# A change to a kernel

A Trainium2 kernel in Tile for eight cores. Each change is traced through the code before it is run; then its result is given, and at the end why.

## The inputs

From the reference program:

~~~python
D_MODEL = 1024
BATCH = 1
SEQ = 512
DEPTH = 2
POOL_WIDTH = 256
POOL_GROUPS = 4
POOL_GROUP_DIM = POOL_WIDTH // POOL_GROUPS
POOL_WINDOWS = (2, 4, 8, 16)
ATTN_HEADS = 4
ATTN_QK_DIM = 64
ATTN_V_DIM = 2 * ATTN_QK_DIM
ATTN_QK_WIDTH = ATTN_HEADS * 2 * ATTN_QK_DIM
ATTN_WIDTH = ATTN_HEADS * ATTN_V_DIM
Q_BLOCK = 128
LRU_WIDTH = 256
LRU_BLOCKS = 4
LRU_BLOCK_DIM = LRU_WIDTH // LRU_BLOCKS
LRU_CONV_WIDTH = 4
LRU_C = 8.0
LRU_DIRECTIONS = 2
N_BRANCH = 3
D_FF = 2816
NORM_EPS = 1e-6
SUBLN_EPS = 1e-5
IN_SPLITS = (POOL_WIDTH, ATTN_QK_WIDTH, ATTN_QK_WIDTH, ATTN_WIDTH, LRU_WIDTH, LRU_WIDTH, N_BRANCH * D_MODEL)
IN_WIDTH = 256 + 512 + 512 + 512 + 256 + 256 + 3 * 1024
kernel_name = "hybrid_pool_diffattn_rglru_encoder"
_first_inputs = setup_float32
_narrow_inputs = setup_float32
~~~

The reference program's inputs, by name, type and shape, before any split over the cores:

~~~text
x: bfloat16 [1, 512, 1024]
ffn1_norm: bfloat16 [2, 1024]
ffn1_w_in: bfloat16 [2, 1024, 5632]
ffn1_w_out: bfloat16 [2, 2816, 1024]
mix_norm: bfloat16 [2, 1024]
w_in: bfloat16 [2, 1024, 5376]
pool_w: bfloat16 [2, 4, 64, 64]
pool_scale: bfloat16 [2, 256]
attn_lambda: bfloat16 [2, 4, 64]
attn_subln: bfloat16 [2, 128]
lru_conv_w: bfloat16 [2, 4, 256]
lru_conv_b: bfloat16 [2, 256]
lru_w_a: bfloat16 [2, 2, 4, 64, 64]
lru_b_a: bfloat16 [2, 2, 256]
lru_w_x: bfloat16 [2, 2, 4, 64, 64]
lru_b_x: bfloat16 [2, 2, 256]
lru_lambda: bfloat16 [2, 2, 256]
w_branch_pool: bfloat16 [2, 256, 1024]
w_branch_attn: bfloat16 [2, 512, 1024]
w_branch_lru: bfloat16 [2, 256, 1024]
merge_bias: bfloat16 [2, 3, 1024]
w_out: bfloat16 [2, 1024, 1024]
ffn2_norm: bfloat16 [2, 1024]
ffn2_w_in: bfloat16 [2, 1024, 5632]
ffn2_w_out: bfloat16 [2, 2816, 1024]
final_norm: bfloat16 [1024]
~~~

## The kernel

This version passes the check below. Parts that the changes do not touch are left out, as marked.

~~~python
import math
import numpy as np
import concourse.bass as bass
from concourse import mybir
AF = mybir.ActivationFunctionType
OP = mybir.AluOpType
AX = mybir.AxisListType
BF = mybir.dt.bfloat16
F32 = mybir.dt.float32
I32 = mybir.dt.int32
GROUPS = [list(range(8))]
ALL8 = ("core_a", "core_b", "hbm")
PAIR4 = ("core_a", "core_b")
D, S, F, L = 1024, 512, 2816, 2
# ... lines 15 to 33 left out
def _consts():
# ... lines 35 to 49 left out
    sel = np.zeros((2, 64, 128), np.float32)
# ... lines 51 to 56 left out
    ident = np.eye(128, dtype=np.float32)
    fold = np.zeros((64, 32), np.float32)
    for i in range(32):
        fold[i, i] = 0.5
        fold[32 + i, i] = 0.5
    qm = np.zeros((2, 128, 2), np.float32)
# ... lines 63 to 65 left out
def kernel(tc, ins, outs):
# ... lines 67 to 72 left out
    sel_d = nc.inline_tensor(sel_np.astype(ml_dtypes.bfloat16), name="conv_sel")
    ident_d = nc.inline_tensor(ident_np.astype(ml_dtypes.bfloat16), name="ident_c")
    fold_d = nc.inline_tensor(fold_np.astype(ml_dtypes.bfloat16), name="fold_c")
    qm_d = nc.inline_tensor(qm_np, name="query_mask")
    pid = nc.sync.snap(nc.sync.partition_id())
    hid = nc.sync.snap(pid // 2)
    par = nc.sync.snap(pid % 2)
# ... lines 80 to 88 left out
    ):
        def pst(shape=(128, 512), dt=F32, name="ps"):
            return pp.tile(list(shape), dt, name=name, tag="ps")
        def dma(o, i, eng=None):
            return (eng or nc.sync).dma_start(out=o, in_=i)
        def gated(anchor, fns):
            for k, fn in enumerate(fns):
                r = fn()
                if k == 0 and anchor is not None:
                    tc.add_manual_dep(
                        r.ins, anchor.ins.name,
                        mybir.DependencyInfo(mybir.DependencyClass.Sync, mybir.DependencyReason.DATA),
                        reason="paced load")
# ... lines 102 to 116 left out
        def mix_loads(l):
# ... lines 118 to 135 left out
            gate = [lambda b=b: dma(wg[:, :, b, :], w[:, :, bass.ds(pid * 128 + 2304 + 1024 * b, 128)])
                    for b in range(3)]
            branch = [lambda h=h: dma(bl[64 * h + 32:64 * h + 64],
                                      ins["w_branch_lru"][l].rearrange("(t p) d -> p t d", p=32))
                      for h in range(2)]
            branch.append(lambda: dma(ba[:], ins["w_branch_attn"][l].rearrange("(t p) d -> p t d", p=128)))
            branch.append(lambda: dma(wom[:], ins["w_out"][l]))
            return proj, gate, branch
        xrow = wp.tile([64, D], BF, name="xrow")
        for h in range(2):
            dma(xrow[32 * h:32 * h + 32, :], ins["x"][0, bass.ds(pid * 32 + 256 * h, 32), :])
        ident = wp.tile([128, 128], BF, name="ident")
        dma(ident[:], ident_d[:, :], nc.scalar)
        gr = wp.tile([16, 128], BF, name="gr")
        gr2 = wp.tile([40, 128], BF, name="gr2")
        dma(gr[0:16], ins["ffn1_norm"].rearrange("l (t p) -> (l t) p", p=128), nc.scalar)
        ones = wp.tile([128, 128], BF, name="ones")
        nc.vector.memset(ones[:], 1.0 / D)
        pr = wp.tile([32, 128], BF, name="pr")
        nc.vector.memset(pr[:], 0.0)
        epst = wp.tile([128, 1], F32, name="epst")
        nc.vector.memset(epst[:], 1e-5)
        epsn = wp.tile([128, 1], F32, name="epsn")
        nc.vector.memset(epsn[:], 1e-6)
        dmy = wp.tile([128, 1], F32, name="dmy")
        lamr = wp.tile([64, 2], BF, name="lamr")
        with nc.allow_non_contiguous_dma(reason="one column a layer"):
            dma(lamr[:], ins["lru_lambda"].rearrange("l a b -> (a b) l"), nc.scalar)
        al = wp.tile([128, 2, 4, 64], BF, name="al")
# ... lines 165 to 195 stand in the diff
            lambda: dma(bias[:], bias_d[bass.ds(pid, 1)].rearrange("o p t s -> (o p) t s")),
            lambda: dma(band[:], band_d[bass.ds(hid, 1)].rearrange("o p t s -> (o p) t s")),
        ]
        def newton_rsqrt(v, n, tag, iters=2):
            y = ap.tile([128, n], F32, name=f"ny{tag}", tag=f"ny{tag}")
            t = ap.tile([128, n], F32, name=f"nt{tag}", tag=f"nt{tag}")
            nc.vector.tensor_scalar(y[:].bitcast(I32), v.bitcast(I32), -0.5, float(0x5F3759DF),
                                    op0=OP.mult, op1=OP.add)
            yield
            for _ in range(iters):
                nc.vector.tensor_tensor(t[:], y[:], y[:], op=OP.mult)
                yield
                nc.vector.scalar_tensor_tensor(t[:], t[:], -0.5, v, op0=OP.mult, op1=OP.mult)
                yield
                nc.vector.scalar_tensor_tensor(y[:], t[:], 1.5, y[:], op0=OP.add, op1=OP.mult)
                yield
            return y
        GOFF = {("f1", 0): 0, ("f1", 1): 8, ("mx", 0): 16, ("mx", 1): 24, ("f2", 0): 32, ("f2", 1): 40,
                ("fin", 0): 48}
        gains = wp.tile([128, 56], F32, name="gains")
        last = {}
# ... lines 217 to 230 left out
        def send_x(cc, s, gt, k, xg):
            inc = cc.remote_dma_broadcast_einops(gt[0][k][:], xg[:].rearrange("p t i -> p (t i)"),
                                                 remote_sem=cc.sems[s + k], repeat="R p f -> S p R f")
# ... lines 234 to 253 left out
        def send_p(cc, s, r, sa, k):
            inc = cc.remote_dma_broadcast_einops(r[k][:], sa[k][:].rearrange("p s t i -> p s (t i)"),
                                                 remote_sem=cc.sems[s + k], rearrange="R p S f -> S p R f")
# ... lines 257 to 267 left out
        def post(h, r, x, gkey, res, cc=None, s=0, gt=None, quick=False, closing=None):
# ... lines 269 to 330 left out
            else:
                send_r(cc, s, gt, y[:])
                res["g"] = G(gt)
            if ctx:
                ctx.__exit__(None, None, None)
            yield "R"
        def steps(*fns):
            for f in fns:
                f()
                yield
        def table(fn):
            nc.scalar.activation(dmy[:], epst[:], fn)
        def warm(n):
            ps = pst()
            for _ in range(n):
                nc.tensor.matmul(ps[:, :128], lhsT=ones[:], rhs=ones[:], start=True, stop=True)
        def until(gen, label):
            for v in gen:
                if v == label:
                    return
        def weave(p, q):
            live = [p, q]
            while live:
                for z in list(live):
                    try:
# ... lines 356 to 362 stand in the diff
                for t in range(8):
                    last["mm"] = nc.tensor.matmul(ps[:n, :256], lhsT=wi[:, t, u, o:o + n], rhs=g[t],
                                                  start=(t == 0), stop=(t == 7))
            def act(ft, n, pg, pu):
                gt = ap.tile([128, 256], F32, name="gt", tag="gt")
                nc.vector.tensor_tensor(gt[:n], pg[:n, :256], g.rs[:n], op=OP.mult)
                sg = ap.tile([128, 256], F32, name="sg", tag="sg")
                nc.scalar.activation(sg[:n], gt[:n], AF.Silu)
                ut = ap.tile([128, 256], F32, name="ut", tag="ut")
                nc.vector.tensor_tensor(ut[:n], pu[:n, :256], g.rs[:n], op=OP.mult)
                yield
                nc.vector.tensor_tensor(hT[:n, ft], sg[:n], ut[:n], op=OP.mult)
                yield
            p0 = pst(), pst()
            mm(p0[0], 0, 0, 128)
            mm(p0[1], 1, 0, 128)
            yield
            a0 = act(0, 128, *p0)
            next(a0)
            p1 = pst(), pst()
            mm(p1[0], 0, 128, 128)
            mm(p1[1], 1, 128, 128)
            yield
            run(a0)
            a1 = act(1, 128, *p1)
            next(a1)
            p2 = pst(), pst()
            mm(p2[0], 0, 256, 96)
            yield
# ... lines 392 to 398 stand in the diff
                for ft in range(2):
                    for dp in range(4):
                        for j in range(2):
                            dt = 2 * dp + j
# ... lines 403 to 408 stand in the diff
                        nc.tensor.matmul(po[dp][:, 256 * j:256 * j + 256],
                                         lhsT=wo[:96, 2, 128 * dt:128 * dt + 128], rhs=hT[:96, 2],
                                         start=False, stop=True, skip_group_check=True)
                    evac(sa, po[dp], dp, 0.5)
                    if dp % 2:
                        send_p(cc, 0, r, sa, dp // 2)
            res["r"] = r
            yield
        LAM0 = [0.8 - 0.6 * math.exp(-0.3 * l) for l in range(L)]
        P = {}
        PV = {}
        def prep_tables():
            t = [wp.tile([64, 2], F32, name=f"sp{i}") for i in range(8)]
            nc.vector.tensor_scalar(t[0][:], lamr[:], -1.0, None, op0=OP.mult)
            nc.vector.tensor_tensor(t[1][:], t[0][:], lamr[:], op=OP.min)
            nc.scalar.activation(t[2][:], t[1][:], AF.Exp)
            yield
            lpr = mp.tile([128, 4, 64], F32, name="lpr")
            sm = mp.tile([128, 4], F32, name="lsm")
# ... lines 428 to 430 left out
            nc.vector.tensor_scalar(t[3][:], t[2][:], 1.0, None, op0=OP.add)
            nc.vector.tensor_reduce(sm[:], lpr[:], axis=AX.X, op=OP.add)
            ex = wp.tile([128, 4], F32, name="lex")
            nc.scalar.activation(ex[:], sm[:], AF.Exp)
            nc.scalar.activation(t[4][:], t[3][:], AF.Ln)
            table(AF.Silu)
            PV.update(t=t, ex=ex)
            yield
        def prep_params():
            pt = pst((128, 32), BF, "pt")
            nc.tensor.transpose(pt[:], pr[:], ident[:32, :32])
            pv = wp.tile([128, 32], F32, name="pv")
# ... lines 443 to 449 stand in the diff
            for l in range(L):
                pq = mp.tile([64, 8, 96], BF, name=f"pwT{l}")
                nc.gpsimd.memset(pq[:, :, 32:64], 0.0)
                pwT.append(pq)
# ... lines 454 to 461 stand in the diff
            for l in range(L):
                pt2 = pst((64, 4, 64), BF, "pt2")
                for g in range(4):
                    nc.tensor.transpose(pt2[:, g], pw[:, l, g], ident[:64, :64])
# ... lines 466 to 516 stand in the diff
                    ps = pst()
                    for r in range(4):
                        nc.tensor.matmul(ps[0:96, 128 * r:128 * r + 128], lhsT=pwT[l][:, 4 * q + r, :],
                                         rhs=bps[l][:, 2 * q + r // 2], start=True, stop=True)
                    nc.scalar.activation(wpl[0:96, 4 * q:4 * q + 4],
                                         ps[0:96].rearrange("p (r d) -> p r d", r=4), AF.Copy)
                P[l] = dict(nlam=nlam[:, l:l + 1], sp=[sc[:, i, l:l + 1] for i in range(2)],
                            br=hb[0:64, 12 + l:13 + l], bi=hb[64:128, 12 + l:13 + l],
                            mb=[hb[:, 24 + 3 * l + b:25 + 3 * l + b] for b in range(3)],
                            sub=sub[:, l:l + 1], dg=dg[:, 4 * l:4 * l + 4], cb=cb[:, l:l + 1], wpl=wpl,
                            lw=lw[64:128, l].rearrange("p a b -> p (a b)"))
        def mixer(l, g0, x, r1, res, pace):
            w, p = W["mix", l], P[l]
            g = [g0, None]
            LX = mp.tile([64, 515], BF, name="LX")
            nc.gpsimd.memset(LX[:, 0:2], 0.0)
            nc.gpsimd.memset(LX[:, 514:515], 0.0)
            GL = mp.tile([128, 256], F32, name="GL")
            nc.gpsimd.memset(GL[:], 0.0)
            GG = mp.tile([128, 256], F32, name="GG")
            KT = mp.tile([128, S], BF, name="KT")
            QF = mp.tile([128, 256], BF, name="QF")
            PT = mp.tile([32, S], BF, name="PT")
            VP = mp.tile([128, 4, 160], BF, name="VP")
            TG = mp.tile([128, 3, S], F32, name="TG")
            XF = mp.tile([128, S], BF, name="XF")
            tr = mp.tile([64, S], F32, name="tr")
            ti = mp.tile([64, S], F32, name="ti")
# ... lines 545 to 550 stand in the diff
                    eng.scalar_tensor_tensor(o, i0, 1.0, i1, op0=OP.add, op1=OP.mult)
                else:
                    eng.tensor_scalar(o, i0, 1.0, None, op0=OP.add)
                    eng.tensor_tensor(o, o, i1, op=OP.mult)
            def proj(h, wt):
                ps = pst()
                for t in range(8):
                    last["mm"] = nc.tensor.matmul(ps[:, :256], lhsT=w[wt][:, t, :], rhs=g[h][t],
                                                  start=(t == 0), stop=(t == 7))
                return ps
            def mulr(h, o, ps, a=0, b=128, sc=None):
                if sc is None:
                    nc.vector.tensor_tensor(o, ps[a:b, :256], g[h].rs[a:b], op=OP.mult)
                else:
                    nc.vector.scalar_tensor_tensor(o, ps[a:b, :256], sc, g[h].rs[a:b], op0=OP.mult, op1=OP.mult)
            def lx_evac(h, ps):
                last["lx"] = nc.vector.tensor_tensor(LX[:, 2 + 256 * h:258 + 256 * h], ps[0:64, :256],
                                                     g[h].rs[0:64], op=OP.mult)
            def lp_evac(h, ps):
                mulr(h, GL[64 * h + 32:64 * h + 64, :], ps, 64, 96)
                mulr(h, PT[:, 256 * h:256 * h + 256], ps, 96, 128)
            def vt_evac(h, ps):
# ... lines 573 to 584 stand in the diff
                for t in range(8):
                    nc.tensor.matmul(ps[:, o:o + 256], lhsT=w["wg"][:, t, b, :], rhs=g[h][t],
                                     start=(t == 0), stop=(t == 7))
                return ps
            def gate_mul(h, b, ps, o=0):
                nc.vector.tensor_tensor(TG[:, b, 256 * h:256 * h + 256], ps[:, o:o + 256], g[h].rs, op=OP.mult)
            def gate_act(h, b):
                v = TG[:, b, 256 * h:256 * h + 256]
                nc.scalar.activation(v, v, AF.Tanh, bias=p["mb"][b], scale=0.5)
            U = mp.tile([128, 256], F32, name="gu")
            def gelu_a():
                nc.gpsimd.tensor_tensor(U[:], GL[:], GL[:], op=OP.mult)
                nc.gpsimd.tensor_scalar(U[:], U[:], 0.044715, 1.0, op0=OP.mult, op1=OP.add)
                nc.gpsimd.tensor_tensor(U[:], U[:], GL[:], op=OP.mult)
            def gelu_b():
                nc.scalar.activation(U[:], U[:], AF.Tanh, scale=math.sqrt(2.0 / math.pi))
                add1_mul(nc.gpsimd, GG[:], U[:], GL[:])
            COL = [(0, 255), (255, 512)]
            def conv(k):
                c0, c1 = COL[k]
                ps = pst()
                for j in range(4):
                    nc.tensor.matmul(ps[:, :c1 - c0], lhsT=p["dg"][:, j], rhs=LX[:, c0 + j:c1 + j],
                                     start=(j == 0), stop=(j == 3))
                nc.scalar.activation(XF[:, c0:c1], ps[:, :c1 - c0], AF.Identity, bias=p["cb"])
            def lru_gate(k):
                c0, c1 = COL[k]
                ps = pst()
                nc.tensor.matmul(ps[:, :c1 - c0], lhsT=p["lw"], rhs=XF[64:128, c0:c1], start=True, stop=True)
                nc.scalar.activation(tr[:, c0:c1], ps[0:64, :c1 - c0], AF.Tanh, bias=p["br"], scale=0.5)
                nc.scalar.activation(ti[:, c0:c1], ps[64:128, :c1 - c0], AF.Tanh, bias=p["bi"], scale=0.5)
                nc.scalar.activation(th[:, c0:c1], tr[:, c0:c1], AF.Tanh, bias=p["sp"][1], scale=p["sp"][1])
            def lru_a(k):
                c0, c1 = COL[k]
                nc.scalar.activation(aa[:, c0:c1], tr[:, c0:c1], AF.Exp, bias=p["sp"][0], scale=p["sp"][0])
            def lru_i(k, eng):
                c0, c1 = COL[k]
                add1_mul(eng, ti[:, c0:c1], ti[:, c0:c1], XF[0:64, c0:c1])
            def lru_y(k, eng):
# ... lines 624 to 632 stand in the diff
            def scan_f(k):
                c0, c1 = COL[k]
                nc.vector.tensor_tensor_scan(hs[0:32, c0:c1], aa[0:32, c0:c1], ti[0:32, c0:c1],
                                             0.0 if k == 0 else hs[0:32, c0 - 1:c0], op0=OP.mult, op1=OP.add)
            pres = {}
            po1 = post(1, r1, x[1], ("mx", l), pres)
            pl = proj(0, "wl")
            pace(0)
            lx_evac(0, pl)
            pk = proj(0, "wk")
            pq = proj(0, "wq")
            conv(0)
            until(po1, "A")
# ... lines 646 to 684 stand in the diff
                    ps = pst()
                    nc.tensor.matmul(ps[:], lhsT=QT[64 * m:64 * m + 64, 128 * qt:128 * qt + 128],
                                     rhs=KT[64 * m:64 * m + 64, :], start=True, stop=True)
                    pss[qt, m] = ps
# ... lines 689 to 692 left out
            pv_ = proj(1, "wv")
            def soft(qt, m):
                sc = pss[qt, m]
                mn = mp.tile([128, 1], F32, name=f"mn{qt}{m}")
                nc.vector.tensor_tensor_reduce(sc[:], sc[:], bias[:, qt], -1.0, 1e30, OP.add, OP.min, mn[:])
                e = mp.tile([128, S], BF, name=f"e{qt}{m}")
                su = mp.tile([128, 1], F32, name=f"su{qt}{m}")
                nc.scalar.activation(e[:], sc[:], AF.Exp, bias=mn[:], scale=-1.0, accum_out=su[:])
                Ex[qt, m] = e, su
            def diag(qt, m):
                e, su = Ex[qt, m]
                rc = mp.tile([128, 1], F32, name=f"rc{qt}{m}")
                nc.vector.reciprocal(rc[:], su[:])
                if m == 1:
                    nc.vector.tensor_tensor(rc[:], rc[:], p["nlam"], op=OP.mult)
                d = mp.tile([128, 128], BF, name=f"dgm{qt}{m}")
                nc.vector.tensor_scalar(d[:], ident[:], rc[:], None, op0=OP.mult)
                dgs[qt, m] = d
# ... lines 711 to 730 stand in the diff
                    for m in range(2):
                        nc.tensor.matmul(ps[:, 128 * kt:128 * kt + 128],
                                         lhsT=Ex[qt, m][0][:, 128 * kt:128 * kt + 128], rhs=dgs[qt, m][:],
                                         start=(m == 0), stop=(m == 1))
                wt = ap.tile([128, S], BF, name="wt", tag="wt")
                nc.scalar.activation(wt[:], ps[:], AF.Copy)
                return wt
            oa = mp.tile([128, 2, 128], BF, name="oa")
            vs = mp.tile([128, 2], F32, name="vs")
            pa = None
            drs = []
            def att_v(qt, wt):
                po = pst()
# ... lines 744 to 748 left out
                nc.scalar.activation(vs[:, qt:qt + 1], vs[:, qt:qt + 1], AF.Sqrt, bias=epst[:], scale=1.0 / 128)
                return po
            def att_n(qt, po):
                nc.vector.tensor_copy(oa[:, qt], po[:, :128])
                y = ap.tile([128, 1], F32, name="ry", tag="ry")
                nc.vector.reciprocal(y[:], vs[:, qt:qt + 1])
# ... lines 755 to 766 stand in the diff
            wt1 = att_t(1)
            po0 = att_v(0, wt0)
            pq = pst()
            for h in range(2):
                sts = (0, 1, 2) if h == 0 else (1, 2, 3)
                for i, st in enumerate(sts):
# ... lines 773 to 794 stand in the diff
            g10 = gate(1, 0)
            for k, (dst, sr) in ((1, (ata, AT)), (0, (bla, BL))):
                inc = cc.remote_dma_broadcast_einops(dst[:], sr[:], remote_sem=cc.sems[k],
                                                     repeat="R p f -> S p R f")
                cc.wait_inc(cc.sems[k], inc, acquire=[dst[:]])
            bctx.__exit__(None, None, None)
            pace(2)
            rr, sas = [rtiles(h) for h in range(2)], [srcs(h) for h in range(2)]
            actx = block([t[:] for r in rr for t in r], "c")
# ... lines 804 to 810 stand in the diff
            g12 = gate(1, 2)
            gate_mul(1, 1, g10, 256)
            gate_act(1, 1)
            gate_mul(1, 0, g10)
            gate_act(1, 0)
            gate_mul(1, 2, g12)
            gate_act(1, 2)
            ya = pst()
# ... lines 819 to 822 left out
            ys = [(pst(), pst()) for _ in range(2)]
            for R in range(8):
                for h in range(2):
                    a = 64 * h
                    nc.tensor.matmul(ys[h][0][:, :256], lhsT=p["wpl"][a:a + 32, R], rhs=bla[a:a + 32, R, :],
                                     start=(R == 0), stop=(R == 7))
                    nc.tensor.matmul(ys[h][1][:, :256], lhsT=w["bl"][a + 32:a + 64, R],
                                     rhs=bla[a + 32:a + 64, R, :], start=(R == 0), stop=(R == 7))
            mgs = [ap.tile([128, 3, 256], BF, name="mg", tag="mg") for _ in range(2)]
            def merge_a(h):
                nc.vector.scalar_tensor_tensor(mgs[h][:, 0], TG[:, 1, 256 * h:256 * h + 256], 1.0,
                                               ya[:, 256 * h:256 * h + 256], op0=OP.add, op1=OP.mult)
# ... lines 835 to 854 left out
            q0 = [wom(0, dp) for dp in range(2)]
# ... lines 856 to 863 left out
            res["r"] = rr
        def run(f):
            for _ in f:
                pass
# ... lines 868 to 870 left out
        with block([o for gt in gts for o in outs_of(gt)], "b") as cc:
            pgt = pst((128, 16), BF, "pgt")
            nc.tensor.transpose(pgt[:], gr[0:16], ident[:16, :16])
            nc.vector.tensor_copy(gains[:, 0:16], pgt[:])
            next(pt1)
            pxt = pst((128, 8, 64), BF, "pxt")
            for t in range(8):
                nc.tensor.transpose(pxt[:, t, :], xrow[:, 128 * t:128 * t + 128], ident[:64, :64])
            sq = bp.tile([128, 8, 64], BF, name="sqi")
            for h in range(2):
                for k in range(2):
                    a, b = 4 * k, 4 * k + 4
                    xg = bp.tile([128, 4, 32], BF, name=f"xg{h}{k}", tag=f"xg{h}{k}")
                    last["xg"] = nc.vector.tensor_tensor(xg[:], pxt[:, a:b, 32 * h:32 * h + 32],
                                                         gain_bc(("f1", 0), a, b), op=OP.mult)
# ... lines 886 to 891 stand in the diff
            next(pt1)
            v = ap.tile([128, 64], F32, name="vi")
            nc.vector.tensor_scalar(v[:], ss[:], 1e-6, None, op0=OP.add)
            ng = newton_rsqrt(v[:], 64, "ni")
            try:
                while True:
                    next(ng)
            except StopIteration as e:
                y = e.value
            for h in range(2):
                send_r(cc, 3 * h, gts[h], y[:, 32 * h:32 * h + 32])
# ... lines 903 to 921 stand in the diff
        for l in range(L):
# ... lines 923 to 929 stand in the diff
                r0 = unit(0, g[0], "ffn1", l, pend)
# ... lines 931 to 938 stand in the diff
                    if l == 0:
                        gated(last["mm"], mix[0][1][2:] + const_loads[:1])
                    else:
                        gated(last["mm"], mix[1][2])
                if k == 1:
                    if l == 0:
                        gated(last["lx"], mix[0][2] + ffn_loads("ffn2", 0))
                    else:
                        gated(last["lx"], ffn_loads("ffn2", 1))
            mres = {}
            mixer(l, g[0], x, r1, mres, pace)
            x[1] = mres["x1"]
            q0, q1 = {}, {}
# ... lines 952 to 954 left out
            a = post(0, mres["r"][0], x[0], ("f2", l), q0, cc, 0, gts[0])
            b = post(1, mres["r"][1], x[1], ("f2", l), q1, cc, 3, gts[1], closing=pair)
            until(a, "A")
            until(a, "B")
            warm(10)
            until(a, "S")
            until(a, "R")
            until(b, "B")
            x[0], g[0] = q0["x"], q0["g"]
            if not last_l:
# ... lines 965 to 971 stand in the diff
            q0, q1 = {}, {}
            nk = ("fin", 0) if last_l else ("f1", l + 1)
            r1 = unit(1, g[1], "ffn2", l, post(0, r0, x[0], nk, q0))
            x[0], g[0] = q0["x"], q0.get("g")
            if not last_l:
                gated(last["evac"], mix[1][0])
            pres = q1
            pend = post(1, r1, x[1], nk, q1, quick=last_l)
            if last_l:
                table(AF.Sqrt)
        def finish(h, xn):
            po = pst((128, 2, 128), BF, "po")
            for q in range(4):
                for t in range(2):
                    nc.tensor.transpose(po[32 * q:32 * q + 32, t, :], xn[:, 2 * q + t, :], ident[:],
                                        tile_position=(0, 32 * q))
            ob = mp.tile([128, 256], BF, name=f"ob{h}")
            nc.vector.tensor_copy(ob[:], po[:].rearrange("p t i -> p (t i)"))
            og = mp.tile([128, 8, 256], BF, name=f"og{h}", tag=("bla", "ata")[h])
            exchange(og[:], ob[:], f"s{h}", repeat="R p f -> S p R f")
# ... lines 992 to 995 left out
        finish(0, q0["xn"])
        run(pend)
        finish(1, q1["xn"])
~~~

## The check

Each version is built for the chip and then run in the instruction-level simulator with its race detector on. The run must end, and the outputs must be finite and agree with the reference within bounds. A version can fail by a data race, a semaphore race, a deadlock, NaN or inf, wrong values, a read of memory that it has not written, or a refusal by the build. The simulator fills memory that was never written with NaN and refuses most reads of bytes that still belong to an earlier tile. Tile gives a tile its slot at its first write; tiles of one tag take their slots in the order in which the code first writes them, while other ready work may be reordered; a deadlock over slots is found when the kernel is built. The race detector takes semaphore waits and drains, with what follows from them, as order. Queue order serves between TensorE's matmuls and transposes, except in the row-tile case below; on another engine it does not order a compute instruction's write after an earlier compute instruction's read, whatever the distance. It also counts as data races, when nothing orders them, two engines on one PSUM bank and 32-partition quadrant, reads included; two matmuls from different row tiles of one tiling mode into one bank and quadrant; and two Pool instructions in which different Q7 cores both read or both write the same 16 partitions, the cores being counted from each operand's start partition. A wait on an engine's compute instruction covers its earlier compute instructions. Most reads of SBUF or PSUM bytes last written under another tensor's name are refused, padding included.

## Change 1, to the kernel above

~~~diff
--- before.py
+++ after.py
@@ -165,31 +165,32 @@
         dma(al[:], ins["attn_lambda"][:, :, :].unsqueeze(0).to_broadcast([128, 2, 4, 64]), nc.scalar)
         fw = ffn_loads("ffn1", 0)
         gated(None, fw[:4])
-        dma(pr[0:2], ins["attn_subln"][:, :])
-        dma(pr[2:10, 0:64], ins["lru_conv_w"].rearrange("l j c -> (l j) c"))
-        dma(pr[10:12, 0:64], ins["lru_conv_b"][:, :])
-        dma(pr[12:14, 0:64], ins["lru_b_a"].rearrange("l a b -> l (a b)"))
-        dma(pr[12:14, 64:128], ins["lru_b_x"].rearrange("l a b -> l (a b)"))
-        dma(pr[16:24, 0:64], ins["pool_scale"].rearrange("l (g c) -> (l g) c", g=4))
-        dma(pr[24:30], ins["merge_bias"].rearrange("l b d -> (l b) d"))
         sel = wp.tile([64, 128], BF, name="sel")
         pw = wp.tile([64, 2, 4, 64], BF, name="pw")
         lw = wp.tile([128, 2, 4, 32], BF, name="lw")
         bpr = wp.tile([64, 2, 4, 128], BF, name="bpr")
-        for l in range(L):
-            dma(pw[:, l], ins["pool_w"][l].rearrange("g c d -> c g d"))
-            dma(bpr[:, l], ins["w_branch_pool"][l].rearrange("(g c) d -> c g d", g=4))
-        dma(gr2[0:16], ins["mix_norm"].rearrange("l (t p) -> (l t) p", p=128))
-        dma(gr2[16:32], ins["ffn2_norm"].rearrange("l (t p) -> (l t) p", p=128))
-        dma(gr2[32:40], ins["final_norm"].rearrange("(t p) -> t p", p=128))
-        dma(sel[:], sel_d[bass.ds(par, 1)].rearrange("o c d -> (o c) d"))
         qm = wp.tile([128, 2], F32, name="qm")
-        dma(qm[:], qm_d[bass.ds(par, 1)].rearrange("o p t -> (o p) t"))
         fold = wp.tile([64, 32], BF, name="fold")
-        dma(fold[:], fold_d[:, :])
-        for l in range(L):
-            dma(lw[64:128, l, 0:2, :], ins["lru_w_a"][l, :, 0].rearrange("d c e -> c d e"))
-            dma(lw[64:128, l, 2:4, :], ins["lru_w_x"][l, :, 0].rearrange("d c e -> c d e"))
+        def small_loads():
+            dma(pr[0:2], ins["attn_subln"][:, :])
+            dma(pr[2:10, 0:64], ins["lru_conv_w"].rearrange("l j c -> (l j) c"))
+            dma(pr[10:12, 0:64], ins["lru_conv_b"][:, :])
+            dma(pr[12:14, 0:64], ins["lru_b_a"].rearrange("l a b -> l (a b)"))
+            dma(pr[12:14, 64:128], ins["lru_b_x"].rearrange("l a b -> l (a b)"))
+            dma(pr[16:24, 0:64], ins["pool_scale"].rearrange("l (g c) -> (l g) c", g=4))
+            dma(pr[24:30], ins["merge_bias"].rearrange("l b d -> (l b) d"))
+            for l in range(L):
+                dma(pw[:, l], ins["pool_w"][l].rearrange("g c d -> c g d"))
+                dma(bpr[:, l], ins["w_branch_pool"][l].rearrange("(g c) d -> c g d", g=4))
+            dma(gr2[0:16], ins["mix_norm"].rearrange("l (t p) -> (l t) p", p=128))
+            dma(gr2[16:32], ins["ffn2_norm"].rearrange("l (t p) -> (l t) p", p=128))
+            dma(gr2[32:40], ins["final_norm"].rearrange("(t p) -> t p", p=128))
+            dma(sel[:], sel_d[bass.ds(par, 1)].rearrange("o c d -> (o c) d"))
+            dma(qm[:], qm_d[bass.ds(par, 1)].rearrange("o p t -> (o p) t"))
+            dma(fold[:], fold_d[:, :])
+            for l in range(L):
+                dma(lw[64:128, l, 0:2, :], ins["lru_w_a"][l, :, 0].rearrange("d c e -> c d e"))
+                dma(lw[64:128, l, 2:4, :], ins["lru_w_x"][l, :, 0].rearrange("d c e -> c d e"))
         bias = wp.tile([128, 2, S], mybir.dt.float16, name="bias")
         band = wp.tile([128, 4, S], BF, name="band")
         const_loads = [
@@ -356,7 +357,7 @@
                         next(z)
                     except StopIteration:
                         live.remove(z)
-        def ffn(h, g, key, l, res):
+        def ffn(h, g, key, l, res, mid=None):
             wi, wo = W[key, l]
             hT = ap.tile([128, 3, 256], BF, name=f"hT{h}", tag=f"hT{h}")
             def mm(ps, u, o, n):
@@ -392,7 +393,11 @@
             run(a1)
             mm(p2[1], 1, 256, 96)
             yield
-            run(act(2, 96, *p2))
+            a2 = act(2, 96, *p2)
+            next(a2)
+            yield
+            run(a2)
+            yield
             r, sa = rtiles(h), srcs(h)
             with block([t[:] for t in r], f"s{h}") as cc:
                 po = [pst() for _ in range(4)]
@@ -403,6 +408,8 @@
                             nc.tensor.matmul(po[dp][:, 256 * j:256 * j + 256],
                                              lhsT=wo[:, ft, 128 * dt:128 * dt + 128], rhs=hT[:, ft],
                                              start=(ft == 0 and j == 0), stop=False, skip_group_check=True)
+                if mid:
+                    mid()
                 for dp in range(4):
                     for j in range(2):
                         dt = 2 * dp + j
@@ -443,7 +450,12 @@
             nc.vector.tensor_copy(pv[:], pt[:])
             pvb = wp.tile([128, 2], BF, name="pvb")
             nc.vector.tensor_copy(pvb[:], pt[:, 10:12])
-            PV.update(pv=pv, pvb=pvb)
+            PV.update(pv=pv)
+            pc = pst()
+            nc.tensor.matmul(pc[:, 0:2], lhsT=sel[:], rhs=pvb[0:64, :], start=True, stop=True)
+            cb = wp.tile([128, 2], F32, name="cb")
+            nc.vector.tensor_copy(cb[:], pc[:, 0:2])
+            PV["cb"] = cb
             dg = wp.tile([64, 8, 128], BF, name="dg")
             bps = [mp.tile([64, 4, 128], BF, name=f"bps{l}") for l in range(L)]
             pwT = []
@@ -454,8 +466,37 @@
                 for j in range(4 * l, 4 * l + 4):
                     nc.gpsimd.tensor_scalar(dg[:, j], sel[:], pv[0:64, 2 + j:3 + j], None, op0=OP.mult)
             PV.update(dg=dg, bps=bps, pwT=pwT)
-        def prep_pe():
-            pv, pwT, bps = PV["pv"], PV["pwT"], PV["bps"]
+        def prep_rest():
+            t, ex, pv, pwT, bps, dg, cb = (PV[k] for k in ("t", "ex", "pv", "pwT", "bps", "dg", "cb"))
+            hb = wp.tile([128, 32], F32, name="hb")
+            nc.vector.tensor_scalar(hb[:], pv[:], 0.5, None, op0=OP.mult)
+            for l in range(L):
+                for g in range(4):
+                    c = 16 + 4 * l + g
+                    nc.vector.tensor_scalar(bps[l][:, g], bpr[:, l, g], pv[0:64, c:c + 1], None, op0=OP.mult)
+            sub = wp.tile([128, 2], F32, name="sub")
+            for l in range(L):
+                nc.vector.tensor_scalar(sub[:, l:l + 1], pv[:, l:l + 1], 1.0 - LAM0[l], None, op0=OP.mult)
+            nlam = wp.tile([128, 2], F32, name="nlam")
+            for l in range(L):
+                nc.vector.tensor_tensor(nlam[:, l:l + 1], ex[:, 2 * l + 1:2 * l + 2], ex[:, 2 * l:2 * l + 1],
+                                        op=OP.subtract)
+            for l in range(L):
+                nc.vector.tensor_scalar(nlam[:, l:l + 1], nlam[:, l:l + 1], -LAM0[l], None, op0=OP.add)
+            nc.vector.tensor_scalar(t[5][:], t[3][:], -1.0, None, op0=OP.add)
+            nc.vector.tensor_scalar(t[6][:], t[5][:], 1e-30, None, op0=OP.max)
+            nc.vector.tensor_scalar(t[7][:], t[5][:], 0.0, None, op0=OP.is_equal)
+            nc.vector.reciprocal(t[6][:], t[6][:])
+            nc.vector.tensor_tensor(t[7][:], t[7][:], t[2][:], op=OP.mult)
+            nc.vector.tensor_tensor(t[6][:], t[6][:], t[2][:], op=OP.mult)
+            nc.vector.tensor_scalar(t[0][:], t[0][:], 0.0, None, op0=OP.max)
+            nc.vector.tensor_tensor(t[4][:], t[4][:], t[6][:], op=OP.mult)
+            nc.vector.tensor_tensor(t[4][:], t[4][:], t[7][:], op=OP.max)
+            nc.vector.tensor_tensor(t[4][:], t[4][:], t[0][:], op=OP.add)
+            sc = wp.tile([64, 2, 2], F32, name="spc")
+            for i, k in enumerate((-4.0, 4.0)):
+                nc.vector.tensor_scalar(sc[:, i], t[4][:], k, None, op0=OP.mult)
+            PV.update(hb=hb, sub=sub, nlam=nlam, sc=sc)
             pg2 = pst((128, 40), BF, "pgt2")
             nc.tensor.transpose(pg2[:], gr2[:], ident[:40, :40])
             nc.vector.tensor_copy(gains[:, 16:56], pg2[:])
@@ -466,51 +507,12 @@
                 v = pt2[:].rearrange("p g (c i) -> p (g c) i", c=2)
                 nc.scalar.activation(pwT[l][:, :, 0:32], v, AF.Copy)
                 nc.scalar.activation(pwT[l][:, :, 64:96], v, AF.Copy)
-            pc = pst()
-            nc.tensor.matmul(pc[:, 0:2], lhsT=sel[:], rhs=PV["pvb"][0:64, :], start=True, stop=True)
-            cb = wp.tile([128, 2], F32, name="cb")
-            nc.vector.tensor_copy(cb[:], pc[:, 0:2])
-            PV["cb"] = cb
-        def prep_rest():
-            t, ex, pv, pwT, bps, dg, cb = (PV[k] for k in ("t", "ex", "pv", "pwT", "bps", "dg", "cb"))
-            hb = wp.tile([128, 32], F32, name="hb")
-            nc.vector.tensor_scalar(hb[:], pv[:], 0.5, None, op0=OP.mult)
-            for l in range(L):
-                for g in range(4):
-                    c = 16 + 4 * l + g
-                    nc.vector.tensor_scalar(bps[l][:, g], bpr[:, l, g], pv[0:64, c:c + 1], None, op0=OP.mult)
-            yield
-            sub = wp.tile([128, 2], F32, name="sub")
-            for l in range(L):
-                nc.vector.tensor_scalar(sub[:, l:l + 1], pv[:, l:l + 1], 1.0 - LAM0[l], None, op0=OP.mult)
-            nlam = wp.tile([128, 2], F32, name="nlam")
-            for l in range(L):
-                nc.vector.tensor_tensor(nlam[:, l:l + 1], ex[:, 2 * l + 1:2 * l + 2], ex[:, 2 * l:2 * l + 1],
-                                        op=OP.subtract)
-            yield
-            for l in range(L):
-                nc.vector.tensor_scalar(nlam[:, l:l + 1], nlam[:, l:l + 1], -LAM0[l], None, op0=OP.add)
-            nc.vector.tensor_scalar(t[5][:], t[3][:], -1.0, None, op0=OP.add)
-            yield
-            nc.vector.tensor_scalar(t[6][:], t[5][:], 1e-30, None, op0=OP.max)
-            nc.vector.tensor_scalar(t[7][:], t[5][:], 0.0, None, op0=OP.is_equal)
-            yield
-            nc.vector.reciprocal(t[6][:], t[6][:])
-            nc.vector.tensor_tensor(t[7][:], t[7][:], t[2][:], op=OP.mult)
-            yield
-            nc.vector.tensor_tensor(t[6][:], t[6][:], t[2][:], op=OP.mult)
-            nc.vector.tensor_scalar(t[0][:], t[0][:], 0.0, None, op0=OP.max)
-            yield
-            nc.vector.tensor_tensor(t[4][:], t[4][:], t[6][:], op=OP.mult)
-            yield
-            nc.vector.tensor_tensor(t[4][:], t[4][:], t[7][:], op=OP.max)
-            yield
-            nc.vector.tensor_tensor(t[4][:], t[4][:], t[0][:], op=OP.add)
-            yield
-            sc = wp.tile([64, 2, 2], F32, name="spc")
-            for i, k in enumerate((-4.0, 4.0)):
-                nc.vector.tensor_scalar(sc[:, i], t[4][:], k, None, op0=OP.mult)
-            yield
+        def prep_mid():
+            prep_params()
+            prep_rest()
+        def prep_pe():
+            pwT, bps, hb, sub, nlam, sc, dg, cb = (
+                PV[k] for k in ("pwT", "bps", "hb", "sub", "nlam", "sc", "dg", "cb"))
             for l in range(L):
                 wpl = wp.tile([128, 8, 128], BF, name=f"wpl{l}")
                 for q in range(2):
@@ -545,6 +547,7 @@
             aa = mp.tile([64, S], F32, name="aa")
             th = mp.tile([64, S], F32, name="lth")
             hs = mp.tile([64, S], BF, name="hs")
+            SQ = mp.tile([64, 256], F32, name="SQ")
             BL = mp.tile([128, 256], BF, name="BL")
             def add1_mul(eng, o, i0, i1):
                 if eng is nc.vector:
@@ -573,12 +576,16 @@
                 vt = ap.tile([128, 256], BF, name="vt", tag="vt")
                 mulr(h, vt[:], ps)
                 return vt
-            def vp_build(h, vt):
-                pv = pst((128, 2, 160), BF, "pvt")
+            def vp_mm(h, vt, pool, pv=None):
+                pv = pv or pst((128, 2, 160), BF, "pvt")
                 for st in range(2):
-                    nc.tensor.transpose(pv[:, st, 0:128], vt[:, 128 * st:128 * st + 128], ident[:])
-                    nc.tensor.transpose(pv[:, st, 128:160], PT[:, 256 * h + 128 * st:256 * h + 128 * st + 128],
-                                        ident[:32, :32])
+                    if pool:
+                        nc.tensor.transpose(pv[:, st, 128:160],
+                                            PT[:, 256 * h + 128 * st:256 * h + 128 * st + 128], ident[:32, :32])
+                    else:
+                        nc.tensor.transpose(pv[:, st, 0:128], vt[:, 128 * st:128 * st + 128], ident[:])
+                return pv
+            def vp_copy(h, pv):
                 nc.vector.tensor_copy(VP[:, 2 * h:2 * h + 2], pv[:])
             def gate(h, b, ps=None, o=0):
                 ps = ps or pst()
@@ -624,9 +631,21 @@
                 c0, c1 = COL[k]
                 eng.tensor_tensor(tr[:, c0:c1], aa[:, c0:c1], aa[:, c0:c1], op=OP.mult)
                 add1_mul(eng, tr[:, c0:c1], tr[:, c0:c1], th[:, c0:c1])
-            def lru_sq(k):
-                c0, c1 = COL[k]
+            def lru_sq():
+                c0, c1 = COL[1]
                 nc.scalar.activation(th[:, c0:c1], tr[:, c0:c1], AF.Sqrt, scale=0.25)
+            def lru_sq_pool():
+                c0, c1 = COL[0]
+                v = tr[:, c0:c1]
+                y, t = th[:, c0:c1], SQ[:, c0:c1]
+                nc.gpsimd.tensor_scalar(y.bitcast(I32), v.bitcast(I32), -0.5, float(0x5F3759DF),
+                                        op0=OP.mult, op1=OP.add)
+                for m in (1.0, 0.5):
+                    nc.gpsimd.tensor_tensor(t, y, y, op=OP.mult)
+                    nc.gpsimd.tensor_tensor(t, t, v, op=OP.mult)
+                    nc.gpsimd.tensor_scalar(t, t, -0.5 * m, 1.5 * m, op0=OP.mult, op1=OP.add)
+                    nc.gpsimd.tensor_tensor(y, y, t, op=OP.mult)
+                nc.gpsimd.tensor_tensor(y, y, v, op=OP.mult)
             def lru_u(k, eng):
                 c0, c1 = COL[k]
                 eng.tensor_tensor(ti[:, c0:c1], ti[:, c0:c1], th[:, c0:c1], op=OP.mult)
@@ -646,39 +665,41 @@
             mulr(0, KT[:, 0:256], pk)
             pv_ = proj(0, "wv")
             until(po1, "B")
+            nc.vector.scalar_tensor_tensor(QF[:], pq[:, :256], qm[:, 0:1], g[0].rs, op0=OP.mult, op1=OP.mult)
+            vt = vt_evac(0, pv_)
             lru_gate(0)
             table(AF.Exp)
             lru_a(0)
             until(po1, "S")
+            vp0 = vp_mm(0, vt, False)
             g00 = gate(0, 0)
-            table(AF.Sqrt)
             until(po1, "R")
             res["x1"] = pres["x"]
             g[1] = pres["g"]
-            lru_y(0, nc.vector)
-            lru_sq(0)
-            table(AF.Exp)
-            vt = vt_evac(0, pv_)
-            nc.vector.scalar_tensor_tensor(QF[:], pq[:, :256], qm[:, 0:1], g[0].rs, op0=OP.mult, op1=OP.mult)
-            lru_i(0, nc.gpsimd)
-            lru_u(0, nc.gpsimd)
+            mulr(0, PT[:, 0:256], pl, 96, 128)
+            mulr(0, GL[32:64, :], pl, 64, 96)
+            gate_mul(0, 0, g00)
+            gate_act(0, 0)
             bla = mp.tile([128, 8, 256], BF, name="bla", tag="bla")
             ata = mp.tile([128, 8, 256], BF, name="ata", tag="ata")
             bctx = block([bla[:], ata[:]], "b")
             cc = bctx.__enter__()
             pl1 = proj(1, "wl")
+            vp_mm(0, vt, True, vp0)
             pk = proj(1, "wk")
             lx_evac(1, pl1)
             pace(1)
             pq = proj(1, "wq")
             mulr(1, KT[:, 256:512], pk)
-            mulr(0, GL[32:64, :], pl, 64, 96)
+            conv(1)
             mulr(1, GL[96:128, :], pl1, 64, 96)
-            conv(1)
+            mulr(1, PT[:, 256:512], pl1, 96, 128)
+            lru_y(0, nc.vector)
             QT = mp.tile([128, 256], BF, name="QT")
             nc.vector.scalar_tensor_tensor(QT[:], pq[:, :256], qm[:, 1:2], g[1].rs, op0=OP.mult, op1=OP.mult)
             nc.vector.tensor_tensor(QT[:], QT[:], QF[:], op=OP.add)
             gelu_a()
+            lru_i(0, nc.gpsimd)
             Ex, dgs, pss = {}, {}, {}
             def score(qt):
                 for m in range(2):
@@ -711,20 +732,17 @@
             soft(0, 0)
             soft(0, 1)
             gelu_b()
+            lru_sq_pool()
+            lru_u(0, nc.gpsimd)
             soft(1, 0)
             soft(1, 1)
             lru_y(1, nc.vector)
             table(AF.Sqrt)
-            lru_sq(1)
-            mulr(0, PT[:, 0:256], pl, 96, 128)
-            mulr(1, PT[:, 256:512], pl1, 96, 128)
-            vp_build(0, vt)
-            vt1 = vt_evac(1, pv_)
+            lru_sq()
             diag(0, 0)
             diag(0, 1)
-            gate_mul(0, 0, g00)
-            g01 = gate(0, 1)
-            gate(0, 2, g01, 256)
+            vp_copy(0, vp0)
+            vt1 = vt_evac(1, pv_)
             def att_t(qt):
                 ps = pst()
                 for kt in range(4):
@@ -755,12 +773,14 @@
                 dr = ap.tile([128, 128], BF, name="dr", tag="dr")
                 nc.vector.tensor_scalar(dr[:], ident[:], y[:], None, op0=OP.mult)
                 drs.append(dr)
+            g01 = gate(0, 1)
             wt0 = att_t(0)
-            vp_build(1, vt1)
             lru_i(1, nc.vector)
             diag(1, 0)
             diag(1, 1)
-            scan_f(0)
+            vp1 = vp_mm(1, vt1, False)
+            vp_mm(1, vt1, True, vp1)
+            vp_copy(1, vp1)
             lru_u(1, nc.vector)
             nc.vector.tensor_tensor_scan(hs[32:64, ::-1], aa[32:64, ::-1], ti[32:64, ::-1], 0.0,
                                          op0=OP.mult, op1=OP.add)
@@ -773,22 +793,24 @@
                     nc.tensor.matmul(pq[64 * h:64 * h + 32, :256], lhsT=VP[:, st, 128:160],
                                      rhs=band[:, st, 256 * h:256 * h + 256], start=(i == 0), stop=(i == 2))
             po1_ = att_v(1, wt1)
+            gate(0, 2, g01, 256)
+            att_n(0, po0)
+            att_n(1, po1_)
             for h in range(2):
                 nc.scalar.activation(BL[64 * h:64 * h + 32, :], pq[64 * h:64 * h + 32, :256], AF.Copy)
-            table(AF.Silu)
-            att_n(0, po0)
-            scan_f(1)
-            plr = pst()
-            for h in range(2):
-                nc.tensor.matmul(plr[64 * h + 32:64 * h + 64, :256], lhsT=fold[:],
-                                 rhs=hs[:, 256 * h:256 * h + 256], start=True, stop=True)
-            att_n(1, po1_)
             AT = mp.tile([128, 256], BF, name="AT")
             pa = pst()
             for qt in range(2):
                 nc.tensor.matmul(pa[:, 128 * qt:128 * qt + 128], lhsT=oa[:, qt], rhs=drs[qt][:],
                                  start=True, stop=True)
             nc.scalar.activation(AT[:], pa[:, :256], AF.Copy, scale=p["sub"])
+            table(AF.Silu)
+            scan_f(0)
+            scan_f(1)
+            plr = pst()
+            for h in range(2):
+                nc.tensor.matmul(plr[64 * h + 32:64 * h + 64, :256], lhsT=fold[:],
+                                 rhs=hs[:, 256 * h:256 * h + 256], start=True, stop=True)
             for h in range(2):
                 a, b = 64 * h + 32, 64 * h + 64
                 nc.vector.tensor_tensor(BL[a:b, :], plr[a:b, :256], GG[a:b, :], op=OP.mult)
@@ -804,7 +826,6 @@
             cc = actx.__enter__()
             gate_mul(0, 1, g01)
             gate_act(0, 1)
-            gate_act(0, 0)
             gate_mul(0, 2, g01, 256)
             gate_act(0, 2)
             gate(1, 1, g10, 256)
@@ -886,6 +907,7 @@
                     send_x(cc, 3 * h, gts[h], k, xg)
             nc.scalar.activation(sq[:], pxt[:], AF.Square)
             gated(last["xg"], fw[4:])
+            small_loads()
             warm(16)
             ss = sum_sq(sq)
             warm(16)
@@ -903,19 +925,24 @@
                 xt = ap.tile([128, 8, 32], F32, name=f"x{h}", tag=f"x{h}")
                 nc.vector.tensor_copy(xt[:], pxt[:, :, 32 * h:32 * h + 32])
                 x[h], g[h] = xt, G(gts[h])
-        def unit(h, g, key, l, pend=None, hooks=(), labels=("A", "B", "S", "R"), extra=None):
+        def unit(h, g, key, l, pend=None, hooks=(), labels=("A", "B", "S", None), mid=None):
             res = {}
-            f = ffn(h, g, key, l, res)
+            f = ffn(h, g, key, l, res, mid)
             hooks = list(hooks)
             for lab in labels:
                 next(f)
                 if hooks:
                     hooks.pop(0)()
-                if pend:
-                    if extra and lab == "R":
-                        weave(pend, extra)
-                    else:
-                        until(pend, lab)
+                if pend and lab:
+                    until(pend, lab)
+            if pend:
+                for _ in range(3):
+                    next(pend, None)
+                next(f)
+                for _ in range(3):
+                    next(pend, None)
+                next(f)
+                run(pend)
             run(f)
             return res["r"]
         mix = {0: mix_loads(0)}
@@ -923,7 +950,7 @@
             last_l = l + 1 == L
             if l == 0:
                 r0 = unit(0, g[0], "ffn1", 0, None,
-                          [lambda: gated(last["mm"], mix[0][0] + const_loads[1:]), prep_params])
+                          [lambda: gated(last["mm"], mix[0][0] + const_loads[1:])], mid=prep_mid)
                 prep_pe()
                 gated(last["evac"], mix[0][1][:2])
             else:
@@ -931,8 +958,7 @@
                 x[1], g[1] = pres["x"], pres["g"]
                 gated(last["evac"], mix[1][1])
             q0 = {}
-            r1 = unit(1, g[1], "ffn1", l, post(0, r0, x[0], ("mx", l), q0),
-                      extra=prep_rest() if l == 0 else None)
+            r1 = unit(1, g[1], "ffn1", l, post(0, r0, x[0], ("mx", l), q0))
             x[0], g[0] = q0["x"], q0["g"]
             def pace(k, l=l):
                 if k == 0:
@@ -965,7 +991,7 @@
                 loads = ffn_loads("ffn1", 1)
                 gated(last["xg"], loads[:3])
                 mix[1] = mix_loads(1)
-            r0 = unit(0, g[0], "ffn2", l, b, labels=("S", "R"))
+            r0 = unit(0, g[0], "ffn2", l, b, labels=("S", "R", None, None))
             x[1], g[1] = q1["x"], q1["g"]
             if not last_l:
                 gated(last["evac"], loads[3:])
~~~

### Trace

1. The hunks in order:
 - Loads for `pr`, `pw`, `bpr`, `gr2`, `sel`, `qm`, `fold`, `lw` move into `small_loads()`.
 - `ffn` gains `mid`, splits `act(2, …)`, and has two more yields.
 - `prep_params` takes over the `pc`/`cb` matmul.
 - `prep_rest` loses its yields and takes the `pg2` and `pt2` transposes. `prep_pe` takes over the `wpl` matmuls and `P[l]` from it.
 - New tile `SQ` [64,256] F32.
 - `vp_build` splits into `vp_mm` and `vp_copy`.
 - `lru_sq` handles only half 1. `lru_sq_pool` does half 0 on Pool.
 - The mixer order changes: PT, GL, QF, gate 0, conv(1), `lru_y(0)`, scans, AT, `g01`.
 - `small_loads()` is called in the first block.
 - `unit` steps differently, and its callers are adapted.

2. Loads. Is anything read before `small_loads()` writes it? The first `next(pt1)` reads `lamr`, and the printed part of its second step reads `lpr` and `sm`; `lamr` and `al` keep their early loads. The gains for the first exchange come from `gr`, also early. `pr`, `gr2`, `pw`, `bpr` and `sel` are read in `prep_params`/`prep_rest`, `lw`, `qm` and `fold` in the mixer. All are traced after the block holding `small_loads()`. `pr` is memset earlier, so its unloaded rows are zeros. The question closes.

3. Names through PV. `prep_rest` takes `t, ex, pv, pwT, bps, dg, cb`. `t, ex` come from the second `next(pt1)`, the others from `PV.update(pv=pv)`, `PV["cb"] = cb` and `PV.update(dg=dg, bps=bps, pwT=pwT)`. `prep_pe` takes `hb, sub, nlam, sc` from `PV.update(hb=hb, sub=sub, nlam=nlam, sc=sc)`. `pvb` is now only read locally. No yield is left in `prep_rest`, so `prep_mid` really executes it rather than building an unused generator. `prep_pe()` follows `unit(0, …, mid=prep_mid)`, so the order is right.

4. PSUM during `mid`. Four `po` tiles hold open groups, each in its own bank. `mid` adds `pt`, `pc`, `pg2` and two `pt2`. Could a `start` in `mid` clear a `po` group's bits? As the Trainium skill's PSUM page states, `first_mm` clears only the bank containing its output, and two live tiles do not share a bank. Could slots lock? Each new tile ends with one copy (`pv`/`pvb`, `cb`, `gains`, two `pwT` copies) that needs no later PSUM tile. The `p2` pair is freed by `next(a2)`. The bufs count of `pp` is left out, but with four `po` live the others free themselves one after another. No cycle follows.

5. `unit` by hand. The `ffn` yields are: 1 after p0, 2 after p1, 3 after `mm(p2[0]…)`, 4 after `mm(p2[1]…)`, 5 after `next(a2)`, 6 after `run(a2)`, 7 at the end. Four labels consume 1 to 4. With `pend`: three steps of `pend`, `next(f)` to 5, three steps, `next(f)` to 6, then `run(pend)`, then `run(f)`. `next(pend, None)` survives exhaustion. Without `pend`, `run(f)` takes the rest. For ffn2 of half 0, labels `("S", "R", None, None)` also give four advances. The closing context of `b` is left by `run(pend)` at the latest, before the `s{h}` block opens. `res["r"]` is set before yield 7. Where a `unit` takes the post as `pend`, its results `q0`/`q1`/`pres` are read only after that `unit`. The one hook pops at the first label, after the matmul that sets `last["mm"]`.

6. `vp0` across its long life. `vp_mm(0, vt, False)` writes columns 0:128 for st 0 and 1; `vp_mm(0, vt, True, vp0)` writes 128:160; `vp_copy(0, vp0)` reads all 2·160 bf16, 640 bytes, in one bank. Could the later transposes spoil the earlier data? The same PSUM page says a 2-byte transpose clears bits and overwrites its own words; the slices are even in length and 4-byte aligned (byte offsets 0, 256, 320, 576). Nothing accumulates there. PT 0:256 is written by `mulr(0, PT[:, 0:256], pl, 96, 128)` before the pool transposes; PT 256:512 by `mulr(1, …, pl1, …)` before `vp1`'s. The reads of PT have writers. `vt` comes from `vt_evac(0, pv_)` before `vp_mm`, and `pv_` is rebound only later. Row tiles: the K=128 and K=32 transposes are different tiling modes, and the K=32 pair shares one row tile, so the row-tile rule does not bite.

7. PSUM slots in the mixer. What does `vp0` displace? `pl` is now finished before `pl1` is needed, `g00` is consumed by the early `gate_mul(0, 0, g00)`, and `pl1` by its LX, GL and PT reads before the scores. At the scores, the printed live set is `vp0`, four `pss` and the second `pv_`, six, plus a transient for lines left out. By data `vp0`'s last read depends on `pl` and `vt` only, not on a later tile. Later come `g01`, `att_t`, `vp1`, `po0`, `pq`, `po1_`: by data each has a read independent of later allocation, and `g01`'s read `gate_mul(0, 1, g01)` needs its two gates. The second gate's `start` on `g01` clears bits in a bank whose first group is already finished, data intact.

8. `lru_sq_pool`. Columns 0:255 of `th`, `tr` and `SQ` (256 wide) stay in range. `lru_y(0, nc.vector)` finishes reading `th` and writing `tr` earlier in program order, and `th[:, 0:255]` comes from `lru_gate(0)`. First operation: `y` bits = −0.5·v bits + 0x5F3759DF, with int32 views of SBUF and fp32 immediates, the same form as `newton_rsqrt`; Pool may access SBUF. Rounding in fp32 costs some low bits of the guess only. Pass m=1 gives y(1.5 − 0.5y²v); pass m=0.5 gives half the next iterate. The final `y*v` is 0.5·√v, equal to Sqrt with scale 0.25. `SQ` is written by `y*y` before `t*v` reads it.

9. Is v ever zero? At v=0 the guess is about 1.3e19, the first pass gives 2.0e19, its square overflows to inf, and inf·0 is NaN. v is `(aa²+1)*th`, with th = tanh(sp·(1+tr)). Zero needs `tr` exactly −1, a gate preactivation near −17, or a vanishing softplus. With ordinary drawn values neither occurs, and negative v is excluded since tr ≥ −1. This remains the exposed spot but is not a shown failure.

10. Pool cores. `lru_i(0)`, `lru_sq_pool` and `lru_u(0)` all use operands starting at partition 0 over 64 partitions; `gelu_a` and `gelu_b` start at 0 over 128. Core k therefore meets the same 16 partitions in each, and same-core accesses between Pool instructions do not cross. Cross-engine order comes from the dependencies Tile tracks.

11. Scans. The order is `lru_u(0)` on Pool, `lru_u(1)`, the reverse scan on rows 32:64, then `scan_f(0)`, `scan_f(1)` and the `fold` matmul. `scan_f(1)` takes `hs[0:32, 254:255]`, written by `scan_f(0)`. `plr` reads hs after all three scans. AT moves ahead of `scan_f(0)`, `scan_f(1)` and the `fold` matmul and needs `oa` and both `drs`, which `att_n(0)` and `att_n(1)` have filled.

12. Gate 0 and the rest. `gate_act(0, 0)` runs once, early, and its later twin is deleted, so Tanh is not applied twice. GL rows 32:64 and 96:128 are written before `gelu_a`. QF is written before QT adds it. `SQ` adds 1 KiB per partition; the total cannot be formed from the printed lines.

13. Weighing: no certain fault was found. The riskiest new access is Pool's Newton root over `th[:, 0:255]`, closed by `lru_y(0, nc.vector)` ahead of it and `lru_u(0, nc.gpsimd)` behind it, with v positive for ordinary inputs. The remaining doubts are unseen space and slot counts. The forecast is that the version should pass.

Verdict before the run: it passes the check (chance of passing: 82 in 100).

### Result

The version produced NaN or inf.

~~~text
concourse.bass_interp.WorkerFailure: Worker process crashed during simulation: 1 (exit code 1), 2 (exit code 1), 3 (exit code 1), 4 (exit code 1), 5 (exit code 1), 6 (exit code 1), 7 (exit code 1), 8 (exit code 1)
Worker 1 raised bass_rust.NonfiniteError: SQ_726 has 70 nonfinite elements, 0.428921568627451%
(The other workers' errors are in this exception's `raised`, and on stderr.)
~~~

## Trying a fix

Step 9 found it but expected no zero v. Worker 1's 70 nonfinite elements of `SQ_726` at 0.42892 % are of 16320 = 64·255, exactly `SQ[:, c0:c1]` in `lru_sq_pool`. A positive floor on `v` before the guess also covers -0.0; `lru_sq` keeps the table root.

~~~diff
--- before.py
+++ after.py
@@ -639,4 +639,5 @@
                 v = tr[:, c0:c1]
                 y, t = th[:, c0:c1], SQ[:, c0:c1]
+                nc.gpsimd.tensor_scalar(v, v, 1e-30, None, op0=OP.max)
                 nc.gpsimd.tensor_scalar(y.bitcast(I32), v.bitcast(I32), -0.5, float(0x5F3759DF),
                                         op0=OP.mult, op1=OP.add)
~~~

With `v` at least 1e-30 the guess is about 1e15 and its square about 1e30, far below overflow; the result at a floored element is about 5e-16 instead of 0, which is negligible. The clamp works in place on the same 64 partitions, after `lru_y(0, nc.vector)`, and half 0 of `tr` has no later printed reader. It takes no space. A race or wrong value that the early stop hid remains the main risk. Chance of passing: 86 in 100.

The patched version passed the check.

The pass bears out that the nonfinite values came from the root's input and that a floor of 1e-30 removes them; it does not show whether `v` was zero, -0.0 or subnormal, and the patched version was not run on a chip. The patch cures the fault and keeps the root on Pool. It gives up only exactness below the floor, for one more Pool instruction. No other printed place needs the floor.

## Why change 1 failed

The deciding rule is fp32 overflow, read from the code: the guess for a zero is finite, but the first trip scales it by 1.5, and the next `nc.gpsimd.tensor_tensor(t, y, y, op=OP.mult)` leaves the fp32 range. Before the change `AF.Sqrt` with `scale=0.25` took the value directly, with no squared reciprocal root that could overflow, and that version passed the check. The likely source is single gates with `tr` at −1.

On a chip the same fp32 arithmetic (not run) would harm too: the NaN passes through `th` and `lru_u` into the scan.

The trace in hindsight. Step 9 had the exact arithmetic and set it aside with "With ordinary drawn values neither occurs". No printed line bounds the gate preactivation, so that was an assumption about the inputs. The printed code already warned: `prep_rest` guards its reciprocal by `OP.max` with 1e-30 and treats zero apart with `OP.is_equal`, while `lru_sq_pool` has no floor, and tanh in fp32 reaches −1 by rounding.

Step 8's "equal to Sqrt with scale 0.25" holds for positive normal `v`, to the accuracy of two Newton passes, and fails at zero. Step 13's "v positive for ordinary inputs" repeats the assumption, and names ordering lines as closing a risk that was one of value. The message contradicts none of the structural steps, and the patched version passed with the floor as its only difference.

To carry over. Where a square root by function is replaced by a bit-trick reciprocal root times the value, run the loop at exactly zero: without a floor on the input the second square overflows fp32. Do not dismiss zero unless a printed line excludes it.
